# A change to a kernel

A Trainium2 kernel in Tile for eight cores. Each change is traced through the code before it is run; then its result is given, and at the end why.

## The inputs

From the reference program:

~~~python
D_MODEL = 1024
BATCH = 1
SEQ = 1024
DEPTH = 1
CONV_CH = D_MODEL // 2
CONV_WIDTH = 31
DA_HEADS = 4
DA_HEAD_DIM = 64
DA_V_DIM = 2 * DA_HEAD_DIM
ATTN_W = DA_HEADS * DA_V_DIM
N_BRANCH = 2
COL_CONV = 2 * CONV_CH
COL_Q = DA_HEADS * 2 * DA_HEAD_DIM
COL_K = DA_HEADS * 2 * DA_HEAD_DIM
COL_V = ATTN_W
COL_GATE = N_BRANCH * D_MODEL
IN_COLS = COL_CONV + COL_Q + COL_K + COL_V + COL_GATE
N_GROUPS = 4
EXPERTS_PER_GROUP = 8
N_EXPERTS = N_GROUPS * EXPERTS_PER_GROUP
TOP_K_IN_GROUP = 2
D_EXPERT = D_MODEL // 2
Q_BLOCK = 128
ROW_BLOCK = 128
EPS = 1e-6
kernel_name = "hybrid_conv_diffattn_hmoe_block"
_drawn_inputs = setup_float32
def setup_float32(seed: int = 0) -> dict:
    key = jax.random.key(0)
    ks = jax.random.split(key, 26)
    f32 = jnp.float32
    def nrm(k, shape, scale):
        return jax.random.normal(k, shape, f32) * scale
    L, D, C = DEPTH, D_MODEL, CONV_CH
    return {
        "x": nrm(ks[0], (BATCH, SEQ, D), 1.0),
        "attn_norm_g": 1.0 + nrm(ks[1], (L, D), 0.05),
        "w_in": nrm(ks[2], (L, D, IN_COLS), D ** -0.5),
        "conv_dw_w": nrm(ks[3], (L, CONV_WIDTH, C), CONV_WIDTH ** -0.5),
        "conv_dw_b": nrm(ks[4], (L, C), 0.02),
        "conv_ln_g": 1.0 + nrm(ks[5], (L, C), 0.05),
        "conv_ln_b": nrm(ks[6], (L, C), 0.02),
        "w_conv_out": nrm(ks[7], (L, C, D), C ** -0.5),
        "q_norm_g": 1.0 + nrm(ks[8], (L, DA_HEAD_DIM), 0.05),
        "k_norm_g": 1.0 + nrm(ks[9], (L, DA_HEAD_DIM), 0.05),
        "lambda_q1": nrm(ks[10], (L, DA_HEAD_DIM), 0.1),
        "lambda_k1": nrm(ks[11], (L, DA_HEAD_DIM), 0.1),
        "lambda_q2": nrm(ks[12], (L, DA_HEAD_DIM), 0.1),
        "lambda_k2": nrm(ks[13], (L, DA_HEAD_DIM), 0.1),
        "subln_g": 1.0 + nrm(ks[14], (L, DA_V_DIM), 0.05),
        "w_attn_out": nrm(ks[15], (L, ATTN_W, D), ATTN_W ** -0.5),
        "w_out": nrm(ks[16], (L, D, D), D ** -0.5),
        "ffn_norm_g": 1.0 + nrm(ks[17], (L, D), 0.05),
        "w_router_group": nrm(ks[18], (L, D, N_GROUPS), D ** -0.5),
        "b_router_group": nrm(ks[19], (L, N_GROUPS), 0.01),
        "w_router_expert": nrm(ks[20], (L, D, N_EXPERTS), D ** -0.5),
        "b_router_expert": nrm(ks[21], (L, N_EXPERTS), 0.01),
        "w_gate_e": nrm(ks[22], (L, N_EXPERTS, D, D_EXPERT), D ** -0.5),
        "w_up_e": nrm(ks[23], (L, N_EXPERTS, D, D_EXPERT), D ** -0.5),
        "w_down_e": nrm(ks[24], (L, N_EXPERTS, D_EXPERT, D), D_EXPERT ** -0.5),
    }
def setup_float32(seed=0):
    import zlib
    import numpy as np
    out = dict(_drawn_inputs(seed))
    spreads = {}
    factors = {'conv_ln_b': 3.378, 'lambda_q1': 4.68, 'b_router_group': 5.086, 'b_router_expert': 4.785}
    for name, (base, spread) in spreads.items():
        noise = np.random.default_rng([zlib.crc32(name.encode()), seed]).standard_normal(out[name].shape)
        drawn = base * np.exp(spread * noise) if base else spread * noise
        out[name] = __import__('jax').numpy.asarray(drawn.astype(out[name].dtype))
    for name, factor in factors.items():
        out[name] = (out[name] * factor).astype(out[name].dtype)
    return out
def setup_inputs():
    return {k: jnp.asarray(v).astype(jnp.bfloat16) for k, v in setup_float32(0).items()}
~~~

## The kernel

This version passes the check below. Parts that the changes do not touch are left out, as marked.

~~~python
from contextlib import ExitStack
import concourse.bass as bass
from concourse import mybir
from concourse.libnrt import CoreAddress, get_dma_mask_from_physical
from concourse.masks import make_identity
from concourse.replica_groups import logical_to_physical_core_id
BF = mybir.dt.bfloat16
F32 = mybir.dt.float32
I32 = mybir.dt.int32
U32 = mybir.dt.uint32
A = mybir.ActivationFunctionType
OP = mybir.AluOpType
AX = mybir.AxisListType
ET = mybir.EngineType
G8 = [list(range(8))]
EPS = 1e-6
NB = 8
CAP = 128
PAIR = 32
LIMIT = 128
def input_shard_spec():
    e = ("core_a", "core_b", "hbm")
    return {
        "w_gate_e": (None, e, None, None),
        "w_up_e": (None, e, None, None),
        "w_down_e": (None, e, None, None),
        "conv_dw_w": (None, None, e),
        "conv_dw_b": (None, e),
    }
def kernel(tc, ins, outs):
    nc = tc.nc
    pid = nc.sync.partition_id()
    V, S, PE, PL = nc.vector, nc.scalar, nc.tensor, nc.gpsimd
    with (
# ... lines 35 to 39 left out
        tc.tile_pool(name="dram", bufs=1, space=bass.MemoryType.DRAM) as dp,
        tc.manual_schedule(engines={ET.PE, ET.Activation, ET.DVE, ET.Pool, ET.SP}),
    ):
        def bank(shape, tag, bufs, dt=F32):
            return pp.tile(shape, dt, name="ps_" + tag, tag=tag, bufs=bufs)
        ident = cp.tile([128, 128], BF, name="ident")
        make_identity(nc, ident[:])
        ones = cp.tile([128, 128], BF, name="ones")
        V.memset(ones[:], 1.0)
        y2 = wp.tile([128, 33 + 1024], BF, name="y2", tag="ty")
        V.memset(y2[:, 0:512], 0.0)
        tri = cp.tile([128, 128], BF, name="tri")
        PL.affine_select(out=tri[:], in_=ones[:], pattern=[[1, 128]], compare_op=OP.is_ge,
                         fill=0.0, base=0, channel_multiplier=-1)
        stri = cp.tile([128, 128], BF, name="stri")
        PL.affine_select(out=stri[:], in_=ones[:], pattern=[[1, 128]], compare_op=OP.is_ge,
                         fill=0.0, base=-1, channel_multiplier=-1)
        negh = cp.tile([128, 16], F32, name="negh")
        V.memset(negh[:], -0.5)
        iota1 = cp.tile([128, 128], F32, name="iota1")
        PL.iota(iota1[:], [[1, 128]], base=1, channel_multiplier=0, allow_small_or_imprecise_dtypes=True)
        iota1b = cp.tile([128, 128], BF, name="iota1b")
        V.tensor_copy(iota1b[:], iota1[:])
        iotar = cp.tile([128, 128], BF, name="iotar")
        PL.iota(iotar[:], [[32, 8], [1, 16]], base=0, channel_multiplier=0, allow_small_or_imprecise_dtypes=True)
        pcol = cp.tile([128, 1], F32, name="pcol")
        PL.iota(pcol[:], [[0, 1]], base=0, channel_multiplier=1, allow_small_or_imprecise_dtypes=True)
        w_in = ins["w_in"][0]
        xin = ins["x"][0]
        xs = [bp.tile([128, 1024], BF, name=f"x{b}", offset=b * 2048) for b in range(NB)]
        wall = bp.tile([128, 8, 384], BF, name="wall", offset=32768)
        wgt = bp.tile([128, 8, 256], BF, name="wgt", offset=38912)
        def wcol(off, n):
            return w_in[:, bass.ds(off, n)].rearrange("(k p) f -> p k f", p=128)
        def ldx(b):
            nc.sync.dma_start(out=xs[b][:], in_=xin[b * 128:(b + 1) * 128, :])
        rowa = cp.tile([8, 128], BF, name="rowa")
        S.dma_start(out=rowa[:], in_=ins["attn_norm_g"][0].rearrange("(k p) -> k p", p=128))
        rows = cp.tile([32, 128], BF, name="rows")
        V.memset(rows[:], 0.0)
        cw = cp.tile([32, 128], BF, name="cw")
# ... lines 81 to 90 left out
        bc = cp.tile([128, 6, 64], BF, name="bc")
        dwb = cp.tile([128, 64], BF, name="dwb")
        br = cp.tile([128, 40], BF, name="br")
# ... lines 94 to 98 left out
        lng = wp.tile([128, 512], BF, name="lng")
        lnb = wp.tile([128, 512], BF, name="lnb")
        nc.sync.dma_start(out=wgt[:], in_=wcol(2560 + pid * 256, 256))
        xo = wp.tile([128, 1024], BF, name="xo")
# ... lines 103 to 112 left out
        wco = bp.tile([128, 4, 1024], BF, name="wco", offset=98304)
        nc.sync.dma_start(out=wco[:], in_=ins["w_conv_out"][0].rearrange("(k p) f -> p k f", p=128))
        wao = bp.tile([128, 4, 1024], BF, name="wao", offset=106496)
        nc.sync.dma_start(out=wao[:], in_=ins["w_attn_out"][0].rearrange("(k p) f -> p k f", p=128))
        wout = bp.tile([128, 8, 1024], BF, name="wout", offset=114688)
        nc.sync.dma_start(out=wout[:], in_=ins["w_out"][0].rearrange("(k p) f -> p k f", p=128))
        wr = wp.tile([128, 8, 40], BF, name="wr")
# ... lines 120 to 122 left out
        GO = {0: (48, 56, 64), 1: (72, 80, 88), 2: (40, 32, 24), 3: (0, 8, 16)}
        weg, weu, wed = {}, {}, {}
        yc = [dp.tile([256, 1024], BF, name=f"yc{e}") for e in range(3)]
        def ld_e(w, e, gate=True):
            o = GO[e][w] * 1024
            if w < 2:
                t = (weg, weu)[w][e] = bp.tile([128, 8, 512], BF, name=f"w{w}e{e}", offset=o)
                src = ins[("w_gate_e", "w_up_e")[w]][0, e]
            else:
                t = wed[e] = bp.tile([128, 4, 1024], BF, name=f"w{w}e{e}", offset=o)
                src = ins["w_down_e"][0, e]
            if gate:
                V.memset(t[0:1, 0, 0:1], 0.0)
            nc.sync.dma_start(out=t[:], in_=src.rearrange("(k p) f -> p k f", p=128))
        def ld_z(e):
            nc.sync.dma_start(out=yc[e][:].rearrange("(p k) (c f) -> p (k c) f", p=128, f=512),
                              in_=zero[:].unsqueeze(1).to_broadcast([128, 4, 512]))
        def rsq(out, ssq, n, scale):
            t = wk.tile([128, n], F32, name="rsq_t", tag=f"rsq{n}")
            PL.tensor_scalar(out=t[:], in0=ssq, scalar1=scale, scalar2=EPS, op0=OP.mult, op1=OP.add)
            PL.tensor_tensor(out=out, in0=t[:], in1=negh[:, 0:n], op=OP.pow)
        def warm(n, rhs=y2):
            w = bank([128, 512], "s", 2)
            for _ in range(n):
                PE.matmul(w[:], ident[:], rhs[:, 0:512], start=True, stop=True)
        warm(4)
        gat = cp.tile([128, 8], F32, name="gat")
# ... lines 150 to 152 left out
        def late_consts():
            pt = bank([128, 32], "t", 2, BF)
            PE.transpose(pt[:], rows[:], ident[0:32, 0:32])
            V.tensor_copy(gcol[:], pt[:])
            V.tensor_scalar_mul(subg[:], gcol[:, 24:25], 0.8)
        gcol = cp.tile([128, 32], F32, name="gcol")
        wrf = wp.tile([128, 8, 40], F32, name="wrf")
        identf = cp.tile([128, 128], F32, name="identf")
        vals = wp.tile([128, 8, 4, 6], BF, name="vals")
        def wr_consts():
            for k in range(8):
                V.tensor_scalar_mul(wrf[:, k, :], wr[:, k, :], gcol[:, 8 + k:9 + k])
            V.tensor_copy(identf[:], ident[:])
            V.tensor_copy(vals[:, :, :, 0], pcol[:].unsqueeze(2).to_broadcast([128, 8, 4]))
            for b in range(8):
                V.memset(vals[:, b, :, 3], 128.0 * (b + 1))
        def lam_consts():
            V.tensor_tensor(out=lp[:], in0=bc[:, 2:6:2, :], in1=bc[:, 3:6:2, :], op=OP.mult)
            V.tensor_reduce(out=ls[:], in_=lp[:], axis=AX.X, op=OP.add)
            S.activation(le[:], ls[:], A.Exp)
            V.tensor_tensor(out=nlam[:], in0=le[:, 1:2], in1=le[:, 0:1], op=OP.subtract)
            V.tensor_scalar_add(nlam[:], nlam[:], -0.2)
        subg = cp.tile([128, 1], F32, name="subg")
        cwt = cp.tile([128, 32], F32, name="cwt")
        wd = cp.tile([128, 16, 64], BF, name="wd")
        id2 = cp.tile([128, 64], BF, name="id2")
        def conv_consts():
            pt2 = bank([128, 32], "t", 2, BF)
            PE.transpose(pt2[:], cw[:], ident[0:32, 0:32])
            V.tensor_copy(cwt[:], pt2[:])
            V.tensor_copy(id2[0:64, :], ident[0:64, 0:64])
            V.tensor_copy(id2[64:128, :], ident[64:128, 64:128])
            V.tensor_tensor(out=wd[:], in0=id2[:].unsqueeze(1).to_broadcast([128, 16, 64]), op=OP.mult,
                            in1=cwt[:, 30::-2].unsqueeze(2).to_broadcast([128, 16, 64]))
        gqk = cp.tile([128, 64], F32, name="gqk")
        gqe = cp.tile([128, 64], F32, name="gqe")
        gmax = cp.tile([128, 1], F32, name="gmax")
        nbound = cp.tile([128, 1], F32, name="nbound")
        ibound = cp.tile([128, 1], I32, name="ibound")
        def qk_consts():
            V.scalar_tensor_tensor(out=gqk[:], in0=bc[:, 0, :], scalar=0.125, in1=bc[:, 1, :], op0=OP.mult, op1=OP.mult)
            V.tensor_scalar_mul(gqe[:], gqk[:], 2 * EPS ** -0.5)
            V.tensor_reduce(out=gmax[:], in_=gqk[:], axis=AX.X, op=OP.max, apply_absolute_value=True)
            V.tensor_scalar_mul(nbound[:], gmax[:], -64.0)
            V.tensor_scalar(out=ibound[:], in0=gmax[:], scalar1=64.0, scalar2=1e6, op0=OP.mult, op1=OP.min)
        lp = cp.tile([128, 2, 64], F32, name="lp")
        ls = cp.tile([128, 2], F32, name="ls")
        le = cp.tile([128, 2], F32, name="le")
        nlam = cp.tile([128, 1], F32, name="nlam")
        hT = bp.tile([128, 8, 1024], BF, name="hT", offset=16384)
        qkT = wp.tile([64, NB, 2, 128], BF, name="qkT", tag="tqk")
        va = wp.tile([128, NB, 193], BF, name="va", tag="tva")
        V.memset(va[:, :, 192:193], 0.5)
        osend = bp.tile([128, NB, 128], F32, name="osend", offset=0)
        csend = wp.tile([128, NB, 64], BF, name="csend", tag="tcs")
        gsend = bp.tile([128, NB, 256], BF, name="gsend", offset=43008)
        ssx = cp.tile([128, 8], F32, name="ssx")
        msx = cp.tile([128, 8], F32, name="msx")
        rx = cp.tile([128, 8], F32, name="rx")
        ssq = cp.tile([128, 16], F32, name="ssq")
        rqk = cp.tile([128, 16], F32, name="rqk")
# ... lines 214 to 217 left out
        def st_t(b):
            p = bank([128, 8, 128], "t", 2, BF)
            for k in range(8):
                PE.transpose(p[:, k, :], xs[b][:, k * 128:(k + 1) * 128], ident[:])
            V.tensor_tensor(out=hT[:, :, b * 128:(b + 1) * 128], in0=p[:],
                            in1=gat[:].unsqueeze(2).to_broadcast([128, 8, 128]), op=OP.mult)
            junk = wk.tile([128, 1024], BF, name="junk", tag="ba")
            c = slice(b, b + 1)
            S.activation(junk[:], xs[b][:], A.Square, scale=0.0625, accum_out=ssx[:, c])
            PL.tensor_scalar(out=msx[:, c], in0=ssx[:, c], scalar1=4 * EPS, scalar2=None, op0=OP.add)
            PL.tensor_tensor(out=rx[:, c], in0=msx[:, c], in1=negh[:, 0:1], op=OP.pow)
        def st_p(b):
            p = bank([128, 384], "m", 2)
            pj[b] = p
            for c in (slice(0, 256), slice(256, 384)) if b == 0 else (slice(0, 384),):
                for k in range(8):
                    PE.matmul(p[:, c], hT[:, k, b * 128:(b + 1) * 128], wall[:, k, c], start=(k == 0), stop=(k == 7),
                              skip_group_check=True)
            sq = wk.tile([128, 128], BF, name="sq")
            for i in range(2):
# ... lines 238 to 240 left out
            t = wk.tile([128, 2], F32, name="tqk")
            PL.tensor_scalar(out=t[:], in0=ssq[:, c], scalar1=msx[:, b:b + 1], scalar2=None, op0=OP.add)
            PL.tensor_tensor(out=rqk[:, c], in0=t[:], in1=negh[:, 0:2], op=OP.pow)
            th = wk.tile([128, 64], BF, name="th")
# ... lines 245 to 247 left out
        def st_c(b):
            p = pj.pop(b)
            th = ths.pop(b)
            yy = wk.tile([128, 2, 64], BF, name="yy")
            V.scalar_tensor_tensor(out=yy[:], in0=th[:].unsqueeze(1).to_broadcast([128, 2, 64]), scalar=1.0,
                                   in1=va[:, b, 0:64].unsqueeze(1).to_broadcast([128, 2, 64]), op0=OP.add, op1=OP.mult)
            qk = wk.tile([128, 2, 64], BF, name="qk")
            V.scalar_tensor_tensor(out=qk[:, 0, :], in0=p[:, 0:64], scalar=rqk[:, 2 * b:2 * b + 1], in1=gqe[:],
# ... lines 256 to 264 left out
            if b == 7:
                V.tensor_tensor(out=csend[:, 0:7], in0=cps[:, 0:7], in1=dwb[:].unsqueeze(1).to_broadcast([128, 7, 64]), op=OP.add)
            V.tensor_copy(qkT[:, b, :, :], p2[0:64, 0:2, :])
            V.tensor_copy(y2[0:64, 32 + b * 128:160 + b * 128], p2[0:64, 2, :])
            V.tensor_copy(y2[64:128, 33 + b * 128:161 + b * 128], p2[64:128, 2, :])
        def st_s(b):
            pr = wk.tile([128, NB, 128], BF, name="pr", tag="pr")
            prs[b] = pr
            for g in (4, 0) if b >= 4 else (0,):
                n = min(4, b + 1 - g)
                s = bank([128, 4, 128], "s", 2)
                for j in range(n):
                    PE.matmul(s[:, j, :], qkT[:, g + j, 1, :], qkT[:, b, 0, :], start=True, stop=True)
                S.activation(pr[:, g:g + n, :], s[:, 0:n, :], A.Exp, bias=nbound[:])
        def mask(b):
            V.tensor_tensor(out=prs[b][:, b, :], in0=prs[b][:, b, :], in1=tri[:], op=OP.mult)
        def st_o(b, osend, tag="o", bufs=1):
            pr = prs.pop(b)
            o = bank([128, 129], tag, bufs)
            kbs = [kb % (b + 1) for kb in range(4, b + 5)]
            for kb in kbs:
                PE.matmul(o[:], pr[:, kb, :], va[:, kb, 64:193], start=(kb == kbs[0]), stop=(kb == kbs[-1]))
            rl = wk.tile([128, 1], F32, name="rl")
            V.reciprocal(rl[:], o[:, 128:129])
            V.tensor_scalar_mul(osend[:, b, :], o[:, 0:128], rl[:])
        def st_v(b):
            for i in range(16):
                c0 = 32 + b * 128 - 2 * i
                PE.matmul(cps[:, b, :], y2[:, c0:c0 + 128], wd[:, i, :], start=(i == 0), stop=(i == 15),
                          skip_group_check=True)
        def st_g(b, tag="m"):
            p = bank([128, 256], tag, 2)
            for k in range(8):
                PE.matmul(p[:], hT[:, k, b * 128:(b + 1) * 128], wgt[:, k, :], start=(k == 0), stop=(k == 7))
            S.activation(gsend[:, b, :], p[:], A.Tanh, scale=rx[:, b:b + 1])
        crecv = wp.tile([128, 8, 64], BF, name="crecv", tag="tcr")
        orecv = wp.tile([128, 8, 128], F32, name="orecv", tag="to")
        grecv = wp.tile([128, 8, 256], BF, name="grecv", tag="tgr")
        wl = wp.tile([128, 8, 5], F32, name="wl")
        h2d = dp.tile([1024, 1024], BF, name="h2d")
        orecvd = dp.tile([128, 1024], F32, name="orecvd")
        es = ExitStack()
        cc = es.enter_context(tc.collective(replica_groups=G8, sems=4, shared_outs=[crecv[:], orecv[:], grecv[:], orecvd[:]]))
        def exchange(i, out, in_, acquire=None, **pattern):
            inc = cc.remote_dma_broadcast_einops(out, in_, remote_sem=cc.sems[i], **pattern)
            cc.wait_inc(cc.sems[i], inc, acquire=[out if acquire is None else acquire])
        st_t(0)
        st_t(1)
# ... lines 313 to 315 left out
        for i in range(9):
# ... lines 317 to 331 left out
            if 3 <= i <= 6:
                ld_e(*((0, 0), (1, 0), (2, 0), (0, 1))[i - 3])
            if i == 6:
                late_consts()
                iota8 = cp.tile([128, 4, 8], F32, name="iota8")
                PL.iota(iota8[:], [[1, 4], [0, 8]], base=0, channel_multiplier=0, allow_small_or_imprecise_dtypes=True)
                iota32 = cp.tile([128, 32], F32, name="iota32")
                PL.iota(iota32[:], [[1, 32]], base=0, channel_multiplier=0, allow_small_or_imprecise_dtypes=True)
                bound = nc.values_load(ibound[0:1, 0:1], engines=[ET.PE, ET.Activation, ET.DVE, ET.Pool],
                                       min_val=0, max_val=1000000)
        mask(7)
        V.tensor_tensor(out=csend[:, 7, :], in0=cps[:, 7, :], in1=dwb[:], op=OP.add)
        exchange(0, crecv[:], csend[:], rearrange="R p S c -> S p R c")
        st_o(7, osend)
        exchange(1, orecv[:], osend[:], rearrange="R p S c -> S p R c")
        ld_e(1, 1)
        lam_consts()
        for b in range(3, 6):
            st_g(b)
        cr = crecv[:].rearrange("p r c -> p (r c)")
        st = wk.tile([128, 6], F32, name="st")
        V.bn_stats(st[:], cr)
        mv = wk.tile([128, 2], F32, name="mv")
        V.bn_aggr(mv[:], st[:])
        rc = wk.tile([128, 1], F32, name="rc")
        rsq(rc[:], mv[:, 1:2], 1, 1.0)
        cg = wk.tile([128, 512], F32, name="cg", tag="fb", bufs=1)
        V.scalar_tensor_tensor(out=cg[:], in0=cr, scalar=mv[:, 0:1], in1=lng[:], op0=OP.subtract, op1=OP.mult)
        so = wk.tile([128, 4], F32, name="so")
        ro = wk.tile([128, 4], F32, name="ro")
        on = wk.tile([128, 4, 128], BF, name="on", bufs=1)
        aT = wp.tile([128, 4, 128], BF, name="aT")
        od = wk.tile([128, 4, 128], F32, name="od", tag="fa")
        od2 = wk.tile([128, 4, 128], F32, name="od2", tag="fa")
        def at_diff(od, od2, orecv):
            V.scalar_tensor_tensor(out=od, in0=orecv[:, 1:8:2, :], scalar=nlam[:], in1=orecv[:, 0:8:2, :],
                                   op0=OP.mult, op1=OP.add)
            S.activation(od2, od, A.Square)
        def at_rms(od2):
            V.tensor_reduce(out=so[:], in_=od2, axis=AX.X, op=OP.add)
            rsq(ro[:], so[:], 4, 1.0 / 128)
        def at_norm(od):
            for k in range(4):
                V.tensor_scalar_mul(on[:, k, :], od[:, k, :], ro[:, k:k + 1])
        def at_t():
            pa = bank([128, 4, 128], "t", 2, BF)
            for k in range(4):
                PE.transpose(pa[:, k, :], on[:, k, :], ident[:])
            V.tensor_scalar_mul(aT[:], pa[:], subg[:])
        at_diff(od[:], od2[:], orecv)
        cz = wk.tile([128, 512], BF, name="cz", tag="tg", bufs=2)
        V.scalar_tensor_tensor(out=cz[:], in0=cg[:], scalar=rc[:], in1=lnb[:], op0=OP.mult, op1=OP.add)
        ct = wk.tile([128, 512], BF, name="ct", tag="tg", bufs=2)
# ... lines 385 to 388 left out
        cn = wk.tile([128, 512], BF, name="cn", bufs=1)
        V.scalar_tensor_tensor(out=cn[:], in0=ct[:], scalar=1.0, in1=cz[:], op0=OP.add, op1=OP.mult)
        exchange(2, grecv[:], gsend[:], rearrange="R p S c -> S p R c")
        for e, w in ((2, 0), (2, 1)):
            ld_e(w, e, gate=False)
        zero = wp.tile([128, 512], BF, name="zero")
        PL.memset(zero[:], 0.0)
        ld_z(0)
        ld_z(1)
        xe = []
        for e in range(4):
            xe.append(wp.tile([128, 1024], BF, name=f"xe{e}"))
# ... lines 401 to 405 left out
        cT = wp.tile([128, 4, 128], BF, name="cT", tag="tct")
# ... lines 407 to 410 left out
        def conv_mm(hf):
            for k in range(4):
                PE.matmul(pc2[hf][:], cT[:, k, :], wco[:, k, hf * 512:(hf + 1) * 512], start=(k == 0), stop=(k == 3))
# ... lines 414 to 416 left out
        mT = [wp.tile([128, 4, 128], BF, name=f"mT{hf}", tag=("tva", "tcr")[hf]) for hf in range(2)]
        sco = bp.tile([128, 1024], F32, name="sco", offset=8192)
        pro = bp.tile([128, 1024], BF, name="pro", offset=12288)
        prT = bp.tile([128, 8, 128], BF, name="prT", offset=14336)
        osend2 = bp.tile([128, NB, 128], F32, name="osend2", offset=16384)
        orecv2 = bp.tile([128, 8, 128], F32, name="orecv2", offset=8192)
        od3 = bp.tile([128, 2, 4, 128], F32, name="od3", offset=12288)
        smax = cp.tile([128, 1], F32, name="smax")
        with tc.If(bound > 40):
            for b in range(8):
                n = (b + 1) * 128
                for g in range(0, b + 1, 4):
                    c = slice(g * 128, min(n, g * 128 + 512))
                    s = bank([128, 512], "m", 2)
                    for j in range(g, min(b + 1, g + 4)):
                        PE.matmul(s[:, (j - g) * 128:(j - g + 1) * 128], qkT[:, b, 0, :], qkT[:, j, 1, :],
                                  start=True, stop=True)
                    V.tensor_copy(sco[:, c], s[:, 0:c.stop - c.start])
                PL.affine_select(out=sco[:, n - 128:n], in_=sco[:, n - 128:n], pattern=[[-1, 128]],
# ... lines 436 to 450 left out
        def attn_mm(hf):
            for k in range(4):
                PE.matmul(pa2[hf][:], aT[:, k, :], wao[:, k, hf * 512:(hf + 1) * 512], start=(k == 0), stop=(k == 3))
        es.close()
        h2all = [bp.tile([128, 8, 512], BF, name=f"h2all{hf}", offset=8192 * hf) for hf in range(2)]
# ... lines 456 to 461 left out
        mg = wp.tile([128, 1024], BF, name="mg", tag="tmg")
        m0s = []
        for hf in range(2):
            m0s.append(wk.tile([128, 512], F32, name="m0", tag="fa"))
# ... lines 466 to 468 left out
        def out_mm(hf, k0, k1):
            for k in range(k0, k1):
                PE.matmul(px[hf][:], mT[k // 4][:, k % 4, :], wout[:, k, hf * 512:(hf + 1) * 512], start=(k == 0), stop=(k == 7))
        for hf in range(2):
            sl = slice(hf * 512, (hf + 1) * 512)
            m1 = wk.tile([128, 512], F32, name="m1", tag="fb", bufs=1)
# ... lines 475 to 486 left out
        x2 = wp.tile([128, 1024], F32, name="x2", tag="to")
        xb = wp.tile([128, 1024], BF, name="xb", tag="ty")
        s2 = wk.tile([128, 2], F32, name="s2")
        junk2 = wk.tile([128, 1024], BF, name="junk2", tag="ba")
        h2T = [wp.tile([128, n, 128], F32, name=f"h2T{k}", tag=t) for k, n, t in ((0, 4, "tqk"), (4, 2, "tcs"), (6, 2, "tct"))]
        s2t = wk.tile([128, 1], F32, name="s2t")
        r2 = wk.tile([128, 1], F32, name="r2")
        pl = bank([128, 40], "o", 1)
        ph = []
        def out_x2(hf):
            sl = slice(hf * 512, (hf + 1) * 512)
            V.scalar_tensor_tensor(out=x2[:, sl], in0=px[hf][:], scalar=0.5, in1=xo[:, sl], op0=OP.mult, op1=OP.add)
            S.copy(xb[:, sl], x2[:, sl])
            exchange(hf, h2all[hf][:], xb[:, sl], repeat="R p f -> S p R f")
            S.activation(junk2[:, sl], x2[:, sl], A.Square, scale=0.03125, accum_out=s2[:, hf:hf + 1])
        def x2_t(q):
            ph.append(bank([128, 4, 128], "s", 2, F32))
            for k in range(4):
                PE.transpose(ph[q][:, k, :], x2[:, (q * 4 + k) * 128:(q * 4 + k + 1) * 128], identf[:])
        def logit_mm(q):
            for k in range(4 * q, 4 * q + 4):
                PE.matmul(pl[:], h2T[(0, 0, 0, 0, 1, 1, 2, 2)[k]][:, (0, 1, 2, 3, 0, 1, 0, 1)[k], :], wrf[:, k, :], start=(k == 0), stop=(k == 7))
# ... lines 509 to 521 left out
        def heat(n):
            for _ in range(n):
                PE.matmul(hot[:], ident[:], lng[:], start=True, stop=True)
        heat(8)
        wsd = wp.tile([128, 8, 5], F32, name="wsd")
        V.tensor_copy(wsd[:, :, 4], r2[:].to_broadcast([128, 8]))
        lg = wp.tile([128, 40], F32, name="lg")
        V.scalar_tensor_tensor(out=lg[:], in0=pl[:], scalar=r2[:], in1=br[:], op0=OP.mult, op1=OP.add)
        gm = wk.tile([128, 8], F32, name="gm")
        V.max(gm[:], lg[:, 0:8])
        gi = wk.tile([128, 8], U32, name="gi")
        V.max_index(gi[:], gm[:], lg[:, 0:8])
        gif = wk.tile([128, 1], F32, name="gif")
        V.tensor_copy(gif[:], gi[:, 0:1])
        mk = wk.tile([128, 32], F32, name="mk")
        V.tensor_scalar(out=mk[:], in0=iota8[:].rearrange("p a b -> p (a b)"), scalar1=gif[:], scalar2=-1e30,
                        op0=OP.not_equal, op1=OP.mult)
        le2 = wk.tile([128, 32], F32, name="le2")
        V.tensor_tensor(out=le2[:], in0=mk[:], in1=lg[:, 8:40], op=OP.add)
        em = wk.tile([128, 8], F32, name="em")
        V.max(em[:], le2[:])
        nm = wk.tile([128, 1], F32, name="nm")
        PL.tensor_scalar(out=nm[:], in0=gm[:, 0:1], scalar1=-1.0, scalar2=None, op0=OP.mult)
        e2 = wk.tile([128, 1], F32, name="e2")
        S.activation(e2[:], em[:, 0:1], A.Exp, scale=-1.0, bias=em[:, 1:2])
        ge = wk.tile([128, 4], F32, name="ge")
        gs = wk.tile([128, 1], F32, name="gs")
        S.activation(ge[:], lg[:, 0:4], A.Exp, bias=nm[:], accum_out=gs[:])
        ei = wk.tile([128, 8], U32, name="ei")
        V.max_index(ei[:], em[:], le2[:])
        eif = wk.tile([128, 2], F32, name="eif")
        V.tensor_copy(eif[:], ei[:, 0:2])
        den = wk.tile([128, 1], F32, name="den")
        wb = wk.tile([128, 32], F32, name="wb")
        wa = wk.tile([128, 32], F32, name="wa")
        w1 = wk.tile([128, 1], F32, name="w1")
        V.tensor_scalar(out=wb[:], in0=iota32[:], scalar1=eif[:, 1:2], scalar2=e2[:], op0=OP.is_equal, op1=OP.mult)
        V.scalar_tensor_tensor(out=den[:], in0=e2[:], scalar=1.0, in1=gs[:], op0=OP.add, op1=OP.mult)
        V.scalar_tensor_tensor(out=wa[:], in0=iota32[:], scalar=eif[:, 0:1], in1=wb[:], op0=OP.is_equal, op1=OP.add)
        V.reciprocal(w1[:], den[:])
        V.tensor_scalar_mul(wsd[:, :, 0:4], wa[:].rearrange("p (a b) -> p a b", b=4), w1[:])
        exchange(2, wl[:], wsd[:], rearrange="R p S c -> S p R c")
        es.close()
        mo = wk.tile([128, 32], BF, name="mo")
        V.tensor_scalar(out=mo[:].rearrange("p (a b) -> p a b", b=4), in0=wsd[:, :, 0:4], scalar1=0.0, scalar2=None, op0=OP.is_gt)
        pj_ = bank([128, 32], "s", 2)
        PE.matmul(pj_[:], stri[:], mo[:], start=True, stop=True)
        heat(6)
        rv = [bp.tile([128, 2, 1024], BF, name=f"rv{e}", offset=98304 + 4096 * e) for e in range(3)]
        rv += [bp.tile([128, 2, 256], BF, name=f"rv3{q}", offset=110592 + 1024 * q) for q in range(4)]
        fin = [bp.tile([128, 8, 256], BF, name=f"fin{q}", offset=114688 + 4096 * q) for q in range(4)]
        dump = dp.tile([1, 8], F32, name="dump")
        nc.sync.dma_start(out=dump[0:1, 0:1], in_=wsd[0:1, 0:1, 0])
        for hf in range(2):
            nc.sync.dma_start(out=h2d[:, hf * 512:(hf + 1) * 512].rearrange("(r p) f -> p r f", p=128), in_=h2all[hf][:])
        m = wk.tile([128, 8, 4], BF, name="m")
        V.tensor_scalar(out=m[:], in0=wl[:, :, 0:4], scalar1=0.0, scalar2=None, op0=OP.is_gt)
        mf = m[:].rearrange("p a b -> p (a b)")
        pq = bank([128, 96], "s", 2)
        PE.matmul(pq[:, 0:32], stri[:], mf, start=True, stop=False, skip_group_check=True)
        for j in range(1, 8):
            PE.matmul(pq[:, 4 * j:32], ones[:], mf[:, 0:32 - 4 * j], start=False, stop=(j == 7), skip_group_check=True)
        PE.matmul(pq[:, 32:64], stri[:], mf, start=True, stop=True, skip_group_check=True)
        PE.matmul(pq[:, 64:96], ones[:], mf, start=True, stop=True, skip_group_check=True)
        heat(2)
        V.tensor_copy(vals[:, :, :, 1], wl[:, :, 0:4])
        V.tensor_copy(vals[:, :, :, 5], wl[:, :, 4:5].to_broadcast([128, 8, 4]))
        V.tensor_tensor(out=vals[:, :, :, 4], in0=wl[:, :, 0:4], in1=vals[:, :, :, 1], op=OP.subtract)
        pos = wp.tile([128, 32], F32, name="pos")
        V.scalar_tensor_tensor(out=pos[:], in0=pq[:, 0:32], scalar=1.0, in1=mf, op0=OP.add, op1=OP.mult)
        V.tensor_copy(vals[:, :, :, 2], pq[:, 32:64].rearrange("p (a b) -> p a b", b=4))
        ids = wp.tile([128, 4], I32, name="ids")
        sid = wp.tile([128, 4], I32, name="sid")
        wsl = wp.tile([128, 4], F32, name="wsl")
        si = wp.tile([128, 4, 6], F32, name="si")
        ohs = {}
        def ex_oh(e):
            oh = ohs[e] = wk.tile([128, 8, 128], BF, name="oh", tag="ba")
            for b in range(8):
                V.tensor_scalar(out=oh[:, b, :], in0=iota1b[:], scalar1=pos[:, b * 4 + e:b * 4 + e + 1], scalar2=None,
                                op0=OP.is_equal)
        dgs = {}
        def ex_ids(e, c, ids, si, gather=True):
            oh = ohs.pop(e)
            pi = bank([128, 6], "co"[e % 2], 1)
            for b in range(8):
                PE.matmul(pi[:], oh[:, b, :], vals[:, b, e, :], start=(b == 0), stop=(b == 7))
            V.tensor_copy(si[:, c, :], pi[:])
            if not gather:
                return
            V.scalar_tensor_tensor(out=ids[:, c:c + 1], in0=si[:, c, 0:1], scalar=-128.0, in1=si[:, c, 3:4],
                                   op0=OP.add, op1=OP.add)
            PL.indirect_dma_start(out=xe[e][:], out_offset=None, in_=h2d[:],
                                  in_offset=bass.IndirectOffsetOnAxis(ap=ids[:, c:c + 1].bitcast(U32), axis=0),
                                  bounds_check=1023, oob_is_err=False)
            dgs[e] = wk.tile([128, 128], BF, name="dg", bufs=4)
            V.tensor_scalar_mul(dgs[e][:], ident[:], si[:, c, 5:6])
        xts = {}
        hids = {}
        def ex_x(e):
            dg = dgs.pop(e)
            xts[e] = wk.tile([128, 8, 128], BF, name="xT", tag="bb")
            for h in range(0, 8, 4):
                pe_ = bank([128, 4, 128], "t", 2)
                for k in range(4):
                    PE.matmul(pe_[:, k, :], xe[e][:, (h + k) * 128:(h + k + 1) * 128], dg[:], start=True, stop=True)
                ex_g_in(e, h, pe_)
        def ex_g_in(e, h, p):
            V.tensor_tensor(out=xts[e][:, h:h + 4], in0=p[:], op=OP.mult,
                            in1=gcol[:, 8 + h:12 + h].unsqueeze(2).to_broadcast([128, 4, 128]))
        def ex_x0():
            xts[0] = wk.tile([128, 8, 128], BF, name="xT", tag="bb")
            ohx = wk.tile([128, 8, 128], BF, name="ohx", tag="ba")
            for b in range(8):
                V.tensor_scalar(out=ohx[:, b, :], in0=iota1b[:], scalar1=pos[:, b * 4:b * 4 + 1],
                                scalar2=wl[:, b, 4:5], op0=OP.is_equal, op1=OP.mult)
            px0 = [bank([128, 4, 128], "t", 2) for h in range(2)]
            for h in range(2):
                PE.matmul(px0[h][:].rearrange("p a b -> p (a b)"), ident[:], zero[:], start=True, stop=False, skip_group_check=True)
            for h in range(2):
                for b in range(8):
                    for k in range(4):
                        PE.matmul(px0[h][:, k, :], h2all[h][:, b, k * 128:(k + 1) * 128], ohx[:, b, :], start=False,
                                  stop=(b == 7), skip_group_check=True)
                if h == 0:
                    ex_oh(1)
                else:
                    ex_ids(1, 1, ids, si)
                ex_g_in(0, 4 * h, px0[h])
        pgs = {}
        def ex_g(e):
            pg = pgs[e] = bank([128, 4, 128], "m", 2)
            for f in range(4):
                for k in range(8):
                    PE.matmul(pg[:, f, :], weg[e][:, k, f * 128:(f + 1) * 128], xts[e][:, k, :], start=(k == 0), stop=(k == 7))
        def ex_u(e, first=True):
            xT, pg = xts.pop(e), pgs.pop(e)
            pu = bank([128, 4, 128], "s", 2)
            for f in range(4):
                for k in range(8):
                    PE.matmul(pu[:, f, :], weu[e][:, k, f * 128:(f + 1) * 128], xT[:, k, :], start=(k == 0), stop=(k == 7))
            tg = wk.tile([128, 4, 128], BF, name="tg")
            S.activation(tg[:], pg[:], A.Tanh, scale=0.5)
            sg = wk.tile([128, 4, 128], F32, name="sg", tag="fa")
            V.scalar_tensor_tensor(out=sg[:], in0=tg[:], scalar=1.0, in1=pg[:], op0=OP.add, op1=OP.mult)
            hids[e] = wp.tile([128, 4, 128], BF, name=f"hid{e}") if first else wk.tile([128, 4, 128], BF, name="hidx", tag="tg")
            V.tensor_tensor(out=hids[e][:], in0=sg[:], in1=pu[:], op=OP.mult)
        def ex_d(e, hf, ye, w):
            py = bank([128, 512], "co"[hf], 1)
            for f in range(4):
                PE.matmul(py[:], hids[e][:, f, :], wed[e][:, f, hf * 512:(hf + 1) * 512], start=(f == 0), stop=(f == 3))
            S.mul(ye, py[:], w)
        def ex_s(ye, y, rows, bound, **how):
            PL.indirect_dma_start(out=y[:], out_offset=bass.IndirectOffsetOnAxis(ap=rows.bitcast(U32), axis=0),
                                  in_=ye, in_offset=None, bounds_check=bound, oob_is_err=False, **how)
        def ex_w(out, si):
            V.scalar_tensor_tensor(out=out, in0=si[:, :, 1], scalar=1.0, in1=si[:, :, 4], op0=OP.mult, op1=OP.add)
            V.tensor_scalar_mul(out, out, 0.5)
        ex_x0()
        ex_g(0)
        fm = wk.tile([128, 1], F32, name="fm")
        ce = wk.tile([128, 4], F32, name="ce")
        cm = wk.tile([128, 1], F32, name="cm")
        most = wp.tile([128, 2], I32, name="most")
        V.tensor_reduce(out=fm[:], in_=pq[:, 64:96], axis=AX.X, op=OP.max)
        V.tensor_reduce(out=ce[:], in_=pq[:, 64:96].rearrange("p (a b) -> p b a", b=4), axis=AX.X, op=OP.add)
        V.tensor_reduce(out=cm[:], in_=ce[:], axis=AX.X, op=OP.max)
        ex_oh(2)
        ex_ids(2, 2, ids, si)
        ld_e(2, 1)
        ld_e(2, 2)
        ld_z(2)
        for w in range(3):
            ld_e(w, 3, gate=False)
        ex_u(0)
        ex_oh(3)
        ex_ids(3, 3, ids, si)
        ex_oh(0)
        ex_ids(0, 0, ids, si, gather=False)
        fl = wp.tile([128, 8], F32, name="fl")
        rsd = [dp.tile([128, 4096], BF, name=f"rsd{hf}") for hf in range(2)]
        outd = dp.tile([1024, 1024], BF, name="outd")
        es = ExitStack()
        cc = es.enter_context(tc.collective(replica_groups=G8, sems=16, shared_outs=[
            t[:] for t in rv + fin + rsd + [fl, outd]]))
        ex_w(wsl[:], si)
        late = wk.tile([128, 4], F32, name="late")
        V.tensor_scalar(out=late[:], in0=si[:, :, 2], scalar1=float(PAIR) - 0.5, scalar2=4096.0, op0=OP.is_ge, op1=OP.mult)
        V.scalar_tensor_tensor(out=late[:], in0=late[:], scalar=-32.0, in1=si[:, :, 2], op0=OP.add, op1=OP.add)
        V.scalar_tensor_tensor(out=late[:], in0=si[:, :, 3], scalar=0.25, in1=late[:], op0=OP.mult, op1=OP.add)
        V.tensor_copy(sid[:], late[:])
        late2 = wk.tile([128, 1], F32, name="late2")
        V.tensor_scalar_add(late2[:], late[:, 3:4], -16.0)
        perm = wp.tile([128, 2, 128], BF, name="perm", tag="tcs")
        for a, row in enumerate((late[:, 3:4], late2[:])):
            V.tensor_scalar(out=perm[:, a, :], in0=iotar[:], scalar1=row, scalar2=None, op0=OP.is_equal)
        V.scalar_tensor_tensor(out=fm[:], in0=fm[:], scalar=128.0 / PAIR, in1=cm[:], op0=OP.mult, op1=OP.max)
        V.tensor_copy(most[:, 0:1], cm[:])
        exchange(0, fl[:].unsqueeze(2), fm[:], repeat="R p c -> S p R c")
        po = wk.tile([128, 32], F32, name="po")
        V.scalar_tensor_tensor(out=po[:], in0=pj_[:], scalar=1.0, in1=mo[:], op0=OP.add, op1=OP.mult)
        own = wp.tile([128, 4, 2, 8, 16], BF, name="own", tag="tgr")
        pov = po[:].rearrange("p (r e) -> p e r", e=4)
        for e in range(4):
            for a in range(2):
                V.tensor_tensor(out=own[:, e, a], in1=pov[:, e].unsqueeze(2).to_broadcast([128, 8, 16]), op=OP.is_equal,
                                in0=iota1[:, a * 16:a * 16 + 16].unsqueeze(1).to_broadcast([128, 8, 16]))
        ex_x(1)
        def ex_out(e):
            ye = wk.tile([128, 1024], BF, name="ye", tag="pr")
            for hf in range(2):
                ex_d(e, hf, ye[:, hf * 512:(hf + 1) * 512], wsl[:, e:e + 1])
            ex_s(ye[:], yc[e], sid[:, e:e + 1], 255)
        def push(e, y):
            to = rv[e][:].rearrange_multi_partition("(r j) a f -> r j a f", j=16)
            exchange(1 + e, to, y, rv[e][:], rearrange="R (S a j) f -> S R j a f", sizes={"S": 8, "a": 2, "j": 16})
        for e in range(1, 4):
            ex_g(e)
            ex_out(e - 1)
            push(e - 1, yc[e - 1][:])
            if e < 3:
                ex_x(e + 1)
            ex_u(e)
        V.tensor_reduce(out=fm[:], in_=fl[:], axis=AX.X, op=OP.max)
        V.tensor_copy(most[:, 1:2], fm[:])
        ohT = wp.tile([128, 4, 2, 128], BF, name="ohT", tag="tmg")
        po_ = bank([128, 8, 128], "m", 2, BF)
        for i in range(8):
            PE.transpose(po_[:, i, :], own[:, i // 2, i % 2].rearrange("p r j -> p (r j)"), ident[:])
        S.copy(ohT[:].rearrange("p e a t -> p (e a) t"), po_[:])
        yq, pp_, sp = {}, {}, {}
        def last_d(q):
            py = bank([128, 256], "co"[q % 2], 1)
            for f in range(4):
                PE.matmul(py[:], hids[3][:, f, :], wed[3][:, f, q * 256:(q + 1) * 256], start=(f == 0), stop=(f == 3))
            yq[q] = wk.tile([128, 256], BF, name="yq", tag="pr")
            S.mul(yq[q][:], py[:], wsl[:, 3:4])
        def last_p(q):
            pp_ = bank([128, 2, 256], "s", 2)
            sp = wk.tile([128, 2, 256], BF, name="sp", tag="ba" if q < 2 else "bb")
            for a in range(2):
                PE.matmul(pp_[:, a, :], perm[:, a, :], yq[q][:], start=True, stop=True, skip_group_check=True)
            S.copy(sp[:, 0, :], pp_[:, 0, :])
            V.tensor_copy(sp[:, 1, :], pp_[:, 1, :])
            to = rv[3 + q][:].rearrange_multi_partition("(r j) a f -> r j a f", j=16)
            exchange(4 + q, to, sp[:].rearrange_multi_partition("(s j) a f -> s j a f", j=16), rv[3 + q][:],
                     rearrange="R S j a f -> S R j a f")
        pz = {}
        def total(q, es):
            if q not in pz:
                pz[q] = bank([128, 256], "tm"[q // 2], 2)
            for e in es:
                for a in range(2):
                    r = rv[3 + q][:, a, :] if e == 3 else rv[e][:, a, q * 256:(q + 1) * 256]
                    PE.matmul(pz[q][:], ohT[:, e, a, :], r, start=(e == 0 and a == 0), stop=(e == 3 and a == 1))
            if 3 in es:
                V.tensor_tensor(out=fin[q][:, 0, :], in0=pz[q][:], in1=x2[:, q * 256:(q + 1) * 256], op=OP.add)
        last_d(0)
        last_d(1)
        last_p(0)
        last_d(2)
        last_p(1)
        total(0, (0, 1))
        last_d(3)
        last_p(2)
        total(1, (0, 1))
        last_p(3)
        total(0, (2, 3))
        total(2, (0, 1))
        total(1, (2, 3))
        total(3, (0, 1))
        total(2, (2, 3))
        total(3, (2, 3))
        for arm in tc.SwitchCoreId([ET.Pool, ET.SP]):
            rank = arm.logical % 8
            def hop(src, dst):
                at = [logical_to_physical_core_id(arm.logical - rank + r, arm.node_id_4) for r in (src, dst)]
                to = CoreAddress.from_physical(at[1])
                return to.pnc, to.rid, get_dma_mask_from_physical(*at)
            for q in range(4):
                if not rank:
                    nc.sync.dma_start(out=outs[0][0, 0:128, q * 256:(q + 1) * 256], in_=fin[q][:, 0, :])
            for q in range(4):
                if rank:
                    pnc, rid, mask = hop(rank, 0)
                    cc.remote_dma(fin[q][:, rank, :], fin[q][:, 0, :], remote_sem=cc.sems[8 + q], local_sem=cc.sems[15],
                                  pid=pnc, routing_id=rid, dma_engine_mask=mask)
                else:
                    total_inc = sum(bin(hop(r, 0)[2]).count("1") for r in range(1, 8))
                    cc.wait_inc(cc.sems[8 + q], total_inc, acquire=[fin[q][:]])
                    o = outs[0][0, :, q * 256:(q + 1) * 256].rearrange("(r p) f -> p r f", p=128)
                    nc.sync.dma_start(out=o[:, 1:8, :], in_=fin[q][:, 1:8, :])
            if rank:
                cc.wait_inc(cc.sems[15], 4 * bin(mask).count("1"), acquire_for_writing=[t[:] for t in fin], block_collective=True)
        over = nc.values_load(most[0:1, 1:2], min_val=0, max_val=4096)
        yd = [dp.tile([1024, 512], BF, name=f"yd{hf}") for hf in range(2)]
        idx = wp.tile([128, 1], I32, name="idx")
        six = wp.tile([128, 1, 6], F32, name="six")
        wslx = wp.tile([128, 1], F32, name="wslx")
        with tc.If(over > LIMIT):
            for hf in range(2):
                PL.dma_start(out=yd[hf][:].rearrange("(b p) f -> p b f", p=128),
                             in_=zero[:].unsqueeze(1).to_broadcast([128, 8, 512]))
            count = nc.values_load(most[0:1, 0:1], min_val=0, max_val=1024)
            with tc.For_i(0, (count + CAP) // CAP):
                for e in range(4):
                    ex_oh(e)
                    ex_ids(e, 0, idx, six)
                    ex_w(wslx[:], six)
                    ex_x(e)
                    ex_g(e)
                    ex_u(e, first=False)
                    for hf in range(2):
                        ye = wk.tile([128, 512], BF, name="yex", tag="fa")
                        ex_d(e, hf, ye[:], wslx[:])
                        ex_s(ye[:], yd[hf], idx[:], 1023, compute_op=OP.add)
                V.tensor_scalar_add(pos[:], pos[:], -float(CAP))
            rsx = [bp.tile([128, 8, 512], BF, name=f"rsx{hf}", offset=98304 + 8192 * hf) for hf in range(2)]
            fo = wk.tile([128, 1024], BF, name="fo", tag="bb")
            for hf in range(2):
                sl = slice(hf * 512, (hf + 1) * 512)
                exchange(12 + hf, rsd[hf][:].rearrange("p (r f) -> p r f", r=8), yd[hf][:], rearrange="R (S p) f -> S p R f")
                PL.dma_start(out=rsx[hf][:], in_=rsd[hf][:].rearrange("p (r f) -> p r f", r=8))
                px_ = bank([128, 512], "m", 2)
                for r in range(8):
                    PE.matmul(px_[:], ident[:], rsx[hf][:, r, :], start=(r == 0), stop=(r == 7))
                V.tensor_tensor(out=fo[:, sl], in0=px_[:], in1=x2[:, sl], op=OP.add)
# ... lines 849 to 852 left out
~~~

## The check

Each version is built for the chip and then run in the instruction-level simulator with its race detector on. The run must end, and the outputs must be finite and agree with the reference within bounds. A version can fail by a data race, a semaphore race, a deadlock, NaN or inf, wrong values, a read of memory that it has not written, or a refusal by the build. The simulator fills memory that was never written with NaN and refuses most reads of bytes that still belong to an earlier tile. Tile gives a tile its slot at its first write; tiles of one tag take their slots in the order in which the code first writes them, while other ready work may be reordered; a deadlock over slots is found when the kernel is built.

## Change 1, to the kernel above

~~~diff
--- before.py
+++ after.py
@@ -654,10 +654,12 @@
             for f in range(4):
                 for k in range(8):
                     PE.matmul(pg[:, f, :], weg[e][:, k, f * 128:(f + 1) * 128], xts[e][:, k, :], start=(k == 0), stop=(k == 7))
-        def ex_u(e, first=True):
+        def ex_u(e, first=True, mid=None):
             xT, pg = xts.pop(e), pgs.pop(e)
             pu = bank([128, 4, 128], "s", 2)
             for f in range(4):
+                if f == 3 and mid:
+                    mid()
                 for k in range(8):
                     PE.matmul(pu[:, f, :], weu[e][:, k, f * 128:(f + 1) * 128], xT[:, k, :], start=(k == 0), stop=(k == 7))
             tg = wk.tile([128, 4, 128], BF, name="tg")
@@ -677,8 +679,12 @@
         def ex_w(out, si):
             V.scalar_tensor_tensor(out=out, in0=si[:, :, 1], scalar=1.0, in1=si[:, :, 4], op0=OP.mult, op1=OP.add)
             V.tensor_scalar_mul(out, out, 0.5)
+        ld_z(2)
         ex_x0()
         ex_g(0)
+        ex_oh(2)
+        ex_ids(2, 2, ids, si)
+        ld_e(2, 1)
         fm = wk.tile([128, 1], F32, name="fm")
         ce = wk.tile([128, 4], F32, name="ce")
         cm = wk.tile([128, 1], F32, name="cm")
@@ -686,17 +692,16 @@
         V.tensor_reduce(out=fm[:], in_=pq[:, 64:96], axis=AX.X, op=OP.max)
         V.tensor_reduce(out=ce[:], in_=pq[:, 64:96].rearrange("p (a b) -> p b a", b=4), axis=AX.X, op=OP.add)
         V.tensor_reduce(out=cm[:], in_=ce[:], axis=AX.X, op=OP.max)
-        ex_oh(2)
-        ex_ids(2, 2, ids, si)
-        ld_e(2, 1)
+        po = wk.tile([128, 32], F32, name="po")
+        V.scalar_tensor_tensor(out=po[:], in0=pj_[:], scalar=1.0, in1=mo[:], op0=OP.add, op1=OP.mult)
+        ex_oh(3)
+        def mid():
+            ex_x(1)
+            ex_ids(3, 3, ids, si)
+        ex_u(0, mid=mid)
         ld_e(2, 2)
-        ld_z(2)
-        for w in range(3):
-            ld_e(w, 3, gate=False)
-        ex_u(0)
-        ex_oh(3)
-        ex_ids(3, 3, ids, si)
         ex_oh(0)
+        ex_g(1)
         ex_ids(0, 0, ids, si, gather=False)
         fl = wp.tile([128, 8], F32, name="fl")
         rsd = [dp.tile([128, 4096], BF, name=f"rsd{hf}") for hf in range(2)]
@@ -718,15 +723,6 @@
         V.scalar_tensor_tensor(out=fm[:], in0=fm[:], scalar=128.0 / PAIR, in1=cm[:], op0=OP.mult, op1=OP.max)
         V.tensor_copy(most[:, 0:1], cm[:])
         exchange(0, fl[:].unsqueeze(2), fm[:], repeat="R p c -> S p R c")
-        po = wk.tile([128, 32], F32, name="po")
-        V.scalar_tensor_tensor(out=po[:], in0=pj_[:], scalar=1.0, in1=mo[:], op0=OP.add, op1=OP.mult)
-        own = wp.tile([128, 4, 2, 8, 16], BF, name="own", tag="tgr")
-        pov = po[:].rearrange("p (r e) -> p e r", e=4)
-        for e in range(4):
-            for a in range(2):
-                V.tensor_tensor(out=own[:, e, a], in1=pov[:, e].unsqueeze(2).to_broadcast([128, 8, 16]), op=OP.is_equal,
-                                in0=iota1[:, a * 16:a * 16 + 16].unsqueeze(1).to_broadcast([128, 8, 16]))
-        ex_x(1)
         def ex_out(e):
             ye = wk.tile([128, 1024], BF, name="ye", tag="pr")
             for hf in range(2):
@@ -736,12 +732,25 @@
             to = rv[e][:].rearrange_multi_partition("(r j) a f -> r j a f", j=16)
             exchange(1 + e, to, y, rv[e][:], rearrange="R (S a j) f -> S R j a f", sizes={"S": 8, "a": 2, "j": 16})
         for e in range(1, 4):
-            ex_g(e)
+            if e > 1:
+                ex_g(e)
             ex_out(e - 1)
             push(e - 1, yc[e - 1][:])
+            if e == 1:
+                ld_e(0, 3)
+            if e == 2:
+                ld_e(2, 3)
             if e < 3:
                 ex_x(e + 1)
             ex_u(e)
+            if e == 1:
+                ld_e(1, 3)
+                own = wp.tile([128, 4, 2, 8, 16], BF, name="own", tag="tgr")
+                pov = po[:].rearrange("p (r e) -> p e r", e=4)
+                for x in range(4):
+                    for a in range(2):
+                        V.tensor_tensor(out=own[:, x, a], in1=pov[:, x].unsqueeze(2).to_broadcast([128, 8, 16]), op=OP.is_equal,
+                                        in0=iota1[:, a * 16:a * 16 + 16].unsqueeze(1).to_broadcast([128, 8, 16]))
         V.tensor_reduce(out=fm[:], in_=fl[:], axis=AX.X, op=OP.max)
         V.tensor_copy(most[:, 1:2], fm[:])
         ohT = wp.tile([128, 4, 2, 128], BF, name="ohT", tag="tmg")
~~~

### Trace

1. The diff, hunk by hunk.
 - `ex_u` gains `mid`, called before block f == 3 of the `pu` matmuls (PSUM tag "s").
 - `ld_z(2)` moves ahead of `ex_x0()` (DRAM `yc[2]`, SP queue).
 - `ex_oh(2)`, `ex_ids(2, 2, ...)` and `ld_e(2, 1)` move ahead of the three reductions `fm`, `ce` and `cm` (tags "ba", "c").
 - `po` (reads `pj_`, tag "s") moves ahead of `ex_u(0)`. `ex_oh(3)` goes before `ex_u(0)`; `ex_x(1)` and `ex_ids(3, ...)` go inside it (tags "bb", "t", "o").
 - `ld_e(2, 2)` goes after `ex_u(0)`; the three gateless loads of expert 3 are removed; `ex_g(1)` is placed before `ex_ids(0)` (tag "m").
 - `own` (tag "tgr") and the old `ex_x(1)` leave their place.
 - The loop skips `ex_g(1)`, adds gated `ld_e(0, 3)`, `ld_e(2, 3)`, `ld_e(1, 3)`, and builds `own` after `ex_u(1)`.

2. Does interrupting `pu` damage its accumulation? The f groups write 128 columns each of one bank, 512 fp32 = 2 KiB. The Trainium skill's PSUM page says a first matmul clears the written-bits of the whole bank but not the data. Groups f = 0, 1, 2 each run k = 0..7 and are closed before `mid()`. Group f = 3 clears the bits, writes columns 384..511 and adds only there. `mid` writes "t" and "o" banks, never `pu`. The first reader of `pu` is the `hids[0]` multiply, after f = 3. The sums are intact.

3. Slots of tag "s" (2). `pj_` and `pq` hold both before `ex_u(0)`. Does `pu` get one? `pq` is read last by the `fm` and `ce` reductions, and `pj_` by `po`; all are written before `ex_u(0)`, on DVE. PE waits for DVE there. What does DVE need first? `ex_oh(2)` needs the "ba" slot of `ohx`, read by `ex_x0`; the copy of `pi` for expert 2 needs PE's `ex_ids(2)`, which stands before `ex_u(0)` on PE. Thus DVE reaches `po` without anything from `ex_u(0)`. The old text read `pj_` only after `ex_u(0)`, so the new order frees more, not less.

4. Can PE and DVE wait on each other within `mid`? PE order: `pu` f = 0..2, `ex_x(1)` h = 0 and 4, `ex_ids(3)`, `pu` f = 3. DVE order: `ex_oh(3)`, `ex_g_in(1, 0)`, `ex_g_in(1, 4)`, copy of `si[:, 3]`, `ids`, `dgs[3]`, then `sg` and `hids[0]`.
 - `ex_oh(3)` takes a "ba" slot. The sequence is ohx, oh1, oh2, oh3, oh0, unchanged; with two slots oh3 needs oh1, read by `ex_ids(1)` inside `ex_x0`.
 - `ex_x(1)` needs two "t" banks, held by `px0[0]` and `px0[1]`, both read by `ex_g_in(0, ...)` earlier on DVE.
 - It reads `xe[1]` and `dgs[1]`, produced by `ex_ids(1, 1, ...)` in `ex_x0`: the gather is on Pool, the scale on DVE, both earlier.
 - `ex_ids(3)` uses "co"[1] = "o"; its former holder, expert 1's `pi`, was copied out already.
Every arrow points backward in program order; there is no cycle.

5. Does `xts` handling survive? `ex_u(0)` pops `xts[0]` into local `xT`, so f = 3 still has it. `xts[1]` takes another "bb" slot. `xT` of expert 0 is last read by f = 3. If "bb" had only one buffer, `xts[1]` would wait for f = 3 behind it on PE. The declaration is among lines left out. Earlier text gives a hint: in the old loop at e = 1, `ex_x(2)` writes `xts[2]` before `ex_u(1)` reads `xts[1]`, probably two live tiles in the passing version with the PE order fixed. Hence likely at least two slots. New trips: `xts[2]` replaces `xts[0]` after `ex_u(0)`; `xts[3]` at e = 2 replaces `xts[1]` after `ex_u(1)`.

6. `ex_g(1)` before the loop. `pgs[1]` takes the second "m" slot; `pgs[0]` is read by tanh and by `sg` in `ex_u(0)`, earlier in program order. It reads `xts[1]`, complete after `mid`, and `weg[1]`, whose load `ld_e(0, 1)` is the i == 6 entry of the early loop. At e = 1 `if e > 1` skips a second call; at e = 2 and 3 `ex_g` runs as before. `ex_u(1)` pops key 1 from both dicts once. At e = 2, `pgs[2]` needs a slot of `pgs[0]`, long read.

7. The `ex_ids(0)` chain. `ex_oh(0)` needs the slot of oh2, read by `ex_ids(2)`. Its `pi` is in "c", after expert 2's `pi`, already copied. "c"/"o" order is 1:o, 2:c, 3:o, 0:c, as before. PE runs `ex_g(1)` first, needing `ex_g_in(1, ...)` besides what step 6 names. Then `ex_w(wsl[:], si)` reads all four columns of `si`: columns 1, 2, 3 and 0 are written by then, `late` likewise.

8. Expert 3's weights. Are they written before read, and what do they overwrite?
 - `GO[3]` = (0, 8, 16): bytes 0..8191, 8192..16383, 16384..24575.
 - The first two cover `h2all[0]` and `h2all[1]` (8*512*2 = 8192 bytes each). Their readers are the two `h2d` DMAs and `ex_x0`, all earlier in the text. The overflow path gathers from `h2d`, not `h2all`. The third covers part of `hT` and `osend2`, last used long before.
 - `weg[3]` is loaded at e = 1, read by `ex_g(3)` at e = 3. `weu[3]` is loaded at the end of e = 1, read in `ex_u(3)`. `wed[3]` is loaded at e = 2, read in `last_d(0)` after the loop. All three names exist in time.
 - With gate=True, DVE first writes one element of row 0, and the DMA then overwrites it; Tile orders these two writes. DVE's wait is for `h2all` readers already issued and independent of later DVE work, so it ends.

9. Loads on SP inside the collective, after `push`. Could a peer wait close a loop? `push(0, ...)` depends on `ex_out(0)` of each core, which needs `wed[0]` and `hids[0]`, nothing of expert 3. Even if a wait for semaphore 1 stood before `ld_e(0, 3)` on SP, all peers reach their push(0). `push(1)` needs `ex_u(1)` and `wed[1]`; `push(2)` needs `ex_g(3)`, preceded on PE only, and `weg[3]` arrives once push(0) has passed. No cycle. The shared outputs `rv` start at 98304, outside 0..24575. Semaphore indices 0, 1..3, 4..7, 8..15 are unchanged, with no added increment.

10. `ld_z(2)` earlier: `zero` is written by `PL.memset` before `ld_z(0)`, and `yc[2]` is first used by `ex_s` at e = 3. `ld_e(2, 2)` at 24576..32767 covers the old `hT`; `wed[2]` is read at e = 3. Both stay in front of their readers.

11. `own` later: `po` has its own tag and is written once; the inner loop uses `x`, so the outer `e` keeps its value for the rest of the trip. `iota1` is constant. The build of `own` writes e = 0..3, a = 0..1, all of the tile, before the eight transposes after the loop. "tgr" was `grecv`'s slot, released much earlier. Operands are SBUF tiles with the same broadcasts as before, legal on DVE; no new instruction form appears anywhere.

12. Weighing: every moved read has its writer earlier on an in-order engine or behind a tracked dependency, and the counts stay equal. The riskiest new access is `ex_x(1)` inside an open `ex_u(0)`, closed by `xT` being held locally together with the second "bb" slot that step 5 takes as likely. Residual doubt lies in left-out pool declarations. The forecast is that the version passes.

Verdict before the run: it passes the check (chance of passing: 89 in 100).

### Result

The version passed the check.

## Why change 1 passed

A near version deadlocked:

~~~text
concourse.bass_interp.DeadlockException: Deadlock detected!
Tile ps_s_1750 (needed by I-1751, InstMatmult from kernel.py::664) is waiting for a slot of tag 's' of pool 'ps' (bufs=2); all of that tag's slots are held by ps_s_1526, ps_s_1551.
If the tiles on a line above must be live at the same time, raise bufs= for their tag or give some of them another tag.
Core 0, ins I-1752, InstMatmult from kernel.py::664 deadlocked waiting for instruction I-1751, InstMatmult from kernel.py::664 to start in instruction I-1752
Core 0, ins I-1753, InstMatmult from kernel.py::664 deadlocked waiting for instruction I-1752, InstMatmult from kernel.py::664 to start in instruction I-1753
[cut]
~~~

From that version to this one:

~~~diff
--- before.py
+++ after.py
@@ -686,4 +686,13 @@
         ex_ids(2, 2, ids, si)
         ld_e(2, 1)
+        fm = wk.tile([128, 1], F32, name="fm")
+        ce = wk.tile([128, 4], F32, name="ce")
+        cm = wk.tile([128, 1], F32, name="cm")
+        most = wp.tile([128, 2], I32, name="most")
+        V.tensor_reduce(out=fm[:], in_=pq[:, 64:96], axis=AX.X, op=OP.max)
+        V.tensor_reduce(out=ce[:], in_=pq[:, 64:96].rearrange("p (a b) -> p b a", b=4), axis=AX.X, op=OP.add)
+        V.tensor_reduce(out=cm[:], in_=ce[:], axis=AX.X, op=OP.max)
+        po = wk.tile([128, 32], F32, name="po")
+        V.scalar_tensor_tensor(out=po[:], in0=pj_[:], scalar=1.0, in1=mo[:], op0=OP.add, op1=OP.mult)
         ex_oh(3)
         def mid():
@@ -695,11 +704,4 @@
         ex_g(1)
         ex_ids(0, 0, ids, si, gather=False)
-        fm = wk.tile([128, 1], F32, name="fm")
-        ce = wk.tile([128, 4], F32, name="ce")
-        cm = wk.tile([128, 1], F32, name="cm")
-        most = wp.tile([128, 2], I32, name="most")
-        V.tensor_reduce(out=fm[:], in_=pq[:, 64:96], axis=AX.X, op=OP.max)
-        V.tensor_reduce(out=ce[:], in_=pq[:, 64:96].rearrange("p (a b) -> p b a", b=4), axis=AX.X, op=OP.add)
-        V.tensor_reduce(out=cm[:], in_=ce[:], axis=AX.X, op=OP.max)
         fl = wp.tile([128, 8], F32, name="fl")
         rsd = [dp.tile([128, 4096], BF, name=f"rsd{hf}") for hf in range(2)]
@@ -744,11 +746,9 @@
             if e == 1:
                 ld_e(1, 3)
-                po = wk.tile([128, 32], F32, name="po")
-                V.scalar_tensor_tensor(out=po[:], in0=pj_[:], scalar=1.0, in1=mo[:], op0=OP.add, op1=OP.mult)
                 own = wp.tile([128, 4, 2, 8, 16], BF, name="own", tag="tgr")
                 pov = po[:].rearrange("p (r e) -> p e r", e=4)
-                for e in range(4):
+                for x in range(4):
                     for a in range(2):
-                        V.tensor_tensor(out=own[:, e, a], in1=pov[:, e].unsqueeze(2).to_broadcast([128, 8, 16]), op=OP.is_equal,
+                        V.tensor_tensor(out=own[:, x, a], in1=pov[:, x].unsqueeze(2).to_broadcast([128, 8, 16]), op=OP.is_equal,
                                         in0=iota1[:, a * 16:a * 16 + 16].unsqueeze(1).to_broadcast([128, 8, 16]))
         V.tensor_reduce(out=fm[:], in_=fl[:], axis=AX.X, op=OP.max)
~~~

The tightest place is PSUM tag "s", which has two slots. `pj_` and `pq` hold both when `ex_u(0)` asks for `pu`. `pu` can start only after the last reads of a holder: `V.tensor_reduce(out=fm[:], in_=pq[:, 64:96], ...)` and the `ce` reduction for `pq`, and the `po` line with `in0=pj_[:]` for `pj_`. Here all three precede `ex_oh(3)` and `ex_u(0, mid=mid)` on DVE, and none needs anything from `ex_u(0)`, so the slots free.

In the near version the `pq` reductions stood after `ex_ids(0, 0, ids, si, gather=False)` and the `po` line after `ld_e(1, 3)` in the loop, both behind `ex_u(0)`. On DVE in program order they stand behind the `hids[0]` multiply, which reads `pu`, while the `pu` matmul needs a slot they free. The message says this: a matmul tile of tag "s" waits, with all slots held by ps_s_1526 and ps_s_1551; in the printed code `pj_` and `pq` are the last two tiles of that tag written before `pu`, and neither has had its last read. The rule comes from the check's text, that a tile takes its slot at its first write, and the message fits it: here both slots stay held by tiles whose last reader is still to come.

The loop variable, `e` in the near version and `x` here, was a second difference; reusing `e` leaves it at 3 at the end of that trip, but nothing reads it there before the outer loop sets it to 2, so it plays no part in the deadlock.

On a chip. No chip run of this version is shown, and a pass in the simulator leaves that open.

The trace in hindsight. The forecast was right, and step 3 decided it: it places the last readers of `pq` and `pj_` before `ex_u(0)` and finds what DVE needs first. Its remark "The old text read `pj_` only after `ex_u(0)`, so the new order frees more" is right: in the old text `pq` alone gave the slot.

Step 9 is too broad where it says that `ex_out(0)` needs "nothing of expert 3": it uses `wsl` and `sid`, and the instructions that make them read all four columns of `si`, expert 3's included. It needs none of expert 3's weights, and expert 3's column is written earlier, in `mid`, so the conclusion stands. 

Step 11 checked the rename to `x` correctly. Step 5 inferred the "bb" slot count from the passing loop, because its declaration is left out; that this version was built settles that the slots suffice. Step 7's `pi` banks and step 8's offsets recount correctly.

To carry over. When a change moves PE work that opens a new PSUM tile ahead, or moves readers of older tiles of the same tag, check that the last reader of a tile still holding a slot comes before the new tile's first write and does not depend on it.
